# A change to a kernel

A Trainium2 kernel in raw Bass. Each change is traced through the code before it is run; then its result is given, and at the end why.

## The inputs

From the reference program:

~~~python
D_MODEL = 1024
BATCH = 1
SEQ = 512
DEPTH = 2
CHUNK = 64
Q_BLOCK = 128
EPS = 1e-6
MLA_HEADS = 6
MLA_Q_RANK = 256
MLA_KV_RANK = 128
MLA_NOPE = 64
MLA_ROPE = 32
MLA_V = 64
ROPE_THETA = 10000.0
DIFF_HEADS = 6
DIFF_QK = 32
DIFF_V = 2 * DIFF_QK
CH_HEADS = 4
CH_HD = 64
CH_LEFT = 8
CH_BAND = (CH_LEFT + 1) * CHUNK
REL_MAX = 256
N_REL = REL_MAX + CHUNK
MLA_WIDTH = MLA_HEADS * MLA_V
DIFF_WIDTH = DIFF_HEADS * DIFF_V
CH_WIDTH = CH_HEADS * CH_HD
MIX_WIDTH = MLA_WIDTH + DIFF_WIDTH + CH_WIDTH
IN_MLA = MLA_Q_RANK + MLA_KV_RANK + MLA_ROPE
IN_DIFF = 2 * DIFF_HEADS * 2 * DIFF_QK + DIFF_HEADS * DIFF_V
IN_CH = 3 * CH_WIDTH
IN_WIDTH = IN_MLA + IN_DIFF + IN_CH
D_FF = 2816
CONV_W = 3
HEAD_DIM = 64
ROT_DIM = HEAD_DIM // 4
ROPE_THETA_2 = 500000.0
A_Q_HEADS = 8
A_KV_HEADS = 2
A_WINDOW = 128
B_GROUPS = ((128, 1), (512, 4), (2048, 16))
N_B_GROUPS = 3
B_HEADS_PER_GROUP = 4
D_FF_2 = 4 * D_MODEL
PLE_DIM = 256
N_BRANCHES = 2
LN_EPS = 1e-5
B_W = B_HEADS * HEAD_DIM
def setup_inputs(seed=0):
    out = dict(first_inputs(seed))
    for name, value in second_inputs(seed + 1).items():
        if name != "x":
            out[name + "_2"] = value
    return out
def setup_inputs(seed=0):
    import zlib
    import numpy as np
    out = dict(_drawn_inputs(seed))
    spreads = {}
    factors = {'attn_norm': 3.848,
     'mla_q_norm': 8.0,
     'mla_kv_norm': 5.795,
     'diff_norm': 24.944,
     'mla_out_norm': 23.451,
     'chunk_out_norm': 26.044,
     'ffn_norm': 7.211,
     'ffn_conv_b': 6.729,
     'final_norm': 82.061,
     'b_gate_2': 114.825,
     'a_sink_2': 200.0,
     'b_ple_gate_2': 5.865}
    for name, (base, spread) in spreads.items():
        noise = np.random.default_rng([zlib.crc32(name.encode()), seed]).standard_normal(out[name].shape)
        drawn = base * np.exp(spread * noise) if base else spread * noise
        out[name] = __import__('jax').numpy.asarray(drawn.astype(out[name].dtype))
    for name, factor in factors.items():
        out[name] = (out[name] * factor).astype(out[name].dtype)
    return out
~~~

## The kernel

This version passes the check below. Parts that the changes do not touch are left out, as marked.

~~~python
import math
from contextlib import ExitStack
import numpy as np
import concourse.bass as bass
from concourse import mybir
F32 = mybir.dt.float32
F32R = mybir.dt.float32r
I32 = mybir.dt.int32
U8 = mybir.dt.uint8
ALU = mybir.AluOpType
ACT = mybir.ActivationFunctionType
AX = mybir.AxisListType
P = 128
S = 512
NTB = S // P
D = 1024
NC_ = D // P
# ... lines 18 to 24 left out
DIFF_H, DIFF_QK, DIFF_V = 6, 32, 64
CH_H, CH_HD, CHUNK, REL_MAX = 4, 64, 64, 256
# ... lines 27 to 32 left out
FF2_GROUPS = 4
# ... lines 34 to 52 left out
K2 = dict(wa=0, w0=384, w1=768, w2=896, cos=1024, sin=1536, sel=2048)
N_K2 = 2304
BANK = []
# ... lines 56 to 58 left out
USE = [BANK[:_i].count(BANK[_i]) for _i in range(len(BANK))]
class Seq:
    def __init__(self):
        self.unit = self.tile = self.part = self.vgrp = self.chunk = self.val = self.sq = self.norm = 0
# ... lines 63 to 74 left out
def build(nc, xt, weights, cols, k1, k2, relb, pos_row, pos_col, pt, out):
    ctx = ExitStack()
    with ctx:
        sem = lambda n: ctx.enter_context(nc.semaphore(n))
# ... lines 79 to 97 left out
        sq = [place(f"sq{i}", [P, S], F32, take(KB2)) for i in range(4)]
        rx = place("rx", [P, S], F32, take(KB2))
        tmp = [place(f"tmp{i}", [P, S], F32, take(KB2)) for i in range(3)]
# ... lines 101 to 107 left out
        bias = place("bias", [P, CH_H, S], F32, tab_at)
# ... lines 109 to 118 left out
        def carve(at, limit):
            pos = [at]
            def f(name, shape, dtype=F32):
                n = (4 * int(np.prod(shape[1:])) + 31) // 32 * 32
# ... lines 123 to 137 left out
        m_at = cm_at + 3 * KB2
        alibi = {}
        for b in range(2):
            two = [place(f"alibi{b}_{i}", [P, 1280], F32, m_at + i * 5120) for i in range(2)]
            last_one = place(f"alibi{b}_last", [P, 1280], F32, buf_at[b] + 8 * KB2)
# ... lines 143 to 149 stand in the diff
            c_ = carve(buf_at[b], buf_at[b] + 16 * KB2)
            mq[b] = [c_(f"mq{b}_{h}", [P, S]) for h in range(MLA_H)]
            mk[b] = [c_(f"mk{b}_{h}", [P, S]) for h in range(MLA_H)]
            cq[b] = [c_(f"cq{b}_{i}", [P, S]) for i in range(2)]
            ck[b] = [c_(f"ck{b}_{i}", [P, S]) for i in range(2)]
# ... lines 155 to 173 left out
        gate_s += [O2m(f"gate_o{i}", [P, S]) for i in range(4)]
        assert len(gate_s) == 2 * NC_
        O2p = carve(own_at, own_at + own)
        praw = O2p("praw", [P, 2, S])
        phi = O2p("phi", [P, 2, S], F32R)
# ... lines 179 to 184 stand in the diff
        rinv = lambda s: small[:, 48 + s % 16:49 + s % 16]
        esk = lambda s: small[:, 64 + s % 16:65 + s % 16]
        var = small[:, 80:112].rearrange("p (t w) -> p t w", w=8)
        sdv = small[:, 112:144].rearrange("p (t w) -> p t w", w=8)
        rst = small[:, 144:176].rearrange("p (t w) -> p t w", w=8)
# ... lines 190 to 196 left out
        def pcol(name, layer, j):
            c = COL[name, layer] + j
            if c < N_COLS:
                return col[:, c:c + 1]
            c += N_K2 - N_COLS
            return kc2[:, c:c + 1]
# ... lines 203 to 207 left out
        d_free = [sem(f"d_free{i}") for i in range(4)]
# ... lines 209 to 214 left out
        x_ready = sem("x_ready")
        val_ready = sem("val_ready")
        hi_ready = sem("hi_ready")
        lo_ready = sem("lo_ready")
        sq_ready = sem("sq_ready")
        sq_used = sem("sq_used")
        sum_done = sem("sum_done")
        x_summed = sem("x_summed")
# ... lines 223 to 229 left out
        act_step = sem("act_step")
        tab_ready = sem("tab_ready")
        tab_act = sem("tab_act")
        rope_done = sem("rope_done")
# ... lines 234 to 244 left out
        row_done = sem("row_done")
        row_ready = sem("row_ready")
        gate_ready = sem("gate_ready")
        wexp_in = sem("wexp_in")
        wexp = sem("wexp")
# ... lines 250 to 255 stand in the diff
                for qb in range(NTB):
                    n = P * (qb + 1)
                    maps = []
                    for m in range(2):
                        r = slice(64 * (h % 2) + 32 * m, 64 * (h % 2) + 32 * m + 32)
# ... lines 261 to 263 left out
                    slope = float(np.float32(2.0) ** np.float32(-8.0 * (h + 1) / DIFF_H))
                    ts.append(Task(maps, n, "diff", DIFF_QK ** -0.5, [vd[:, kb, h * 64:h * 64 + 64] for kb in range(qb + 1)],
                                   64 * (h % 2), dq[h // 2], qb, h % 2 == 0 and qb == 0, h % 2 == 1 and qb == NTB - 1,
                                   add=alibi[a][h][:, off:off + n], coef=-slope / DIFF_QK ** -0.5,
                                   alibi=DIFF_H * l + h + 1))
            for h in range(CH_H):
                for qb in range(NTB):
                    n = P * (qb + 1)
                    r = slice(64 * (h % 2), 64 * (h % 2) + 64)
                    ts.append(Task([(cq[b][h // 2][r, qb * P:(qb + 1) * P], ck[b][h // 2][r, 0:n])], n, "norm", CH_HD ** -0.5,
                                   [vc[:, kb, h * 64:h * 64 + 64] for kb in range(qb + 1)],
                                   64 * (h % 2), cq[b][h // 2], qb, h % 2 == 0 and qb == 0, h % 2 == 1 and qb == NTB - 1,
                                   add=bias[:, h, S - n:S]))
            for h in range(MLA_H):
                for qb in range(NTB):
                    n = P * (qb + 1)
                    ts.append(Task([(mq[b][h][0:MLA_QK, qb * P:(qb + 1) * P], mk[b][h][0:MLA_QK, 0:n])], n, "norm", MLA_QK ** -0.5,
                                   [vm[:, kb, h * 64:h * 64 + 64] for kb in range(qb + 1)],
                                   64 * (h % 2), mq[b][h - h % 2], qb, h % 2 == 0 and qb == 0, h % 2 == 1 and qb == NTB - 1,
                                   add=kc1[:, S - n:S]))
            return ts
        def tasks_2(l):
            ts = []
            for h in range(A_QH):
                for qb in range(NTB):
# ... lines 289 to 292 left out
                    ts.append(Task([(aq[h // 2][r, qb * P:(qb + 1) * P], ak[0 if kv == h % 2 else 1][r, k0 * P:k1_ * P])],
                                   n, "sink", HD ** -0.5, [v2[:, kb, kv * 64:kv * 64 + 64] for kb in range(k0, k1_)],
                                   64 * (h % 2), aq[h // 2], qb, h % 2 == 0 and qb == 0, h % 2 == 1 and qb == NTB - 1,
                                   add=kc2[:, K2["wa"] + off:K2["wa"] + off + n], sink=pcol("sink", l, h)))
            for g in range(B_G):
                for h in range(B_HG):
                    for qb in range(NTB):
# ... lines 300 to 306 left out
                        ts.append(Task([(bq[c][r, qb * P:(qb + 1) * P], bk[c][r, k0 * P:k1_ * P])], n, "raw", HD ** -0.5,
                                       [v2[:, kb, vo:vo + 64] for kb in range(k0, k1_)],
                                       64 * (h % 2), bq[c], qb, h % 2 == 0 and qb == 0, h % 2 == 1 and qb == NTB - 1,
                                       add=kc2[:, at:at + n], m=mb[:, g, qb, h:h + 1], d=db[:, g, qb, h:h + 1], g=g,
# ... lines 311 to 332 left out
        WBANK = (4, 5, 6, 7, 0, 1)
# ... lines 334 to 369 left out
        def _(pe):
            q = Seq()
            def product(out_ap, w, xx, first, last, need):
                if need is not None:
                    pe.wait_ge(lo_ready, need)
# ... lines 375 to 377 left out
            def tile(slot, bank, off, step, m, src, kcs, need, wait_unit=None, wait_free=None):
                if wait_unit is not None:
                    pe.wait_ge(w_split, wait_unit)
                if wait_free is not None:
                    pe.wait_ge(d_free[bank], wait_free)
# ... lines 383 to 388 left out
            def dense(n, src, nk, need=None, between=None):
                if need is not None and n > 1:
                    for j in range(2):
                        pe.wait_ge(w_split, q.unit + j + 1)
                        if USE[q.tile + j]:
                            pe.wait_ge(d_free[BANK[q.tile + j]], USE[q.tile + j])
                    for kc in range(nk):
                        if between and kc == between[0]:
                            between[1]()
                        pe.wait_ge(lo_ready, need + kc + 1)
# ... lines 399 to 411 left out
                def four(i, js):
                    for j in js:
                        free = USE[t0 + j]
                        tile((u0 + j) % 4, BANK[t0 + j], 0, P, P, src, kcs, need, i * 4 + (u0 + j + 1),
                             (i + free) if t0 >= 4 else (free if free else None)).then_inc(w_used, 1)
# ... lines 417 to 533 left out
            for l in range(L):
                a, b = in_buf[l], 1 - in_buf[l]
                A, B = (hi[a], lo[a]), (hi[b], lo[b])
# ... lines 537 to 548 left out
                def fill(it):
                    bank, slot = BANK[q.tile], q.unit % 4
# ... lines 551 to 589 left out
                    elif it == AT_READY:
# ... lines 591 to 594 left out
                        for b_ in (2, 3):
                            pe.wait_ge(d_free[b_], q.freed(b_))
                    elif it == AT_DIFF:
                        pe.wait_ge(d_free[bank], USE[q.tile])
                        pe.wait_ge(sq_ready, q.sq + 3)
# ... lines 600 to 603 left out
                        last.then_inc(sq_used, 3)
                        q.sq += 3
                        q.tile += 1
                    elif it == AT_CH:
                        pe.wait_ge(d_free[bank], USE[q.tile])
                        q.sq += 2
                        pe.wait_ge(sq_used, q.sq)
# ... lines 611 to 615 left out
                    elif it in (AT_OUT, AT_OUT2):
                        if it == AT_OUT:
                            pe.wait_ge(rs_ready, q.norm + 2)
                        for c in ((None, 0), (1, 2))[it == AT_OUT2]:
                            pe.wait_ge(d_free[BANK[q.tile]], USE[q.tile])
# ... lines 621 to 636 left out
                pe.wait_ge(sq_used, q.sq)
# ... lines 638 to 661 left out
            A, B = (hi[0], lo[0]), (hi[1], lo[1])
            M = (ohi, olo)
            def layer_norm():
                q.mu += NC_ - 1
                pe.wait_ge(x_summed, q.mu)
# ... lines 667 to 671 left out
                pe.wait_ge(sq_used, q.sq)
# ... lines 673 to 676 left out
            for l in range(L):
# ... lines 678 to 683 left out
                pe.wait_ge(rope_done, L * 7 + 17 * l + 5)
# ... lines 685 to 687 left out
                for k, src in enumerate((mb, db)):
                    for g in range(B_G):
                        bank = WBANK[3 * k + g]
# ... lines 691 to 697 left out
                for pair in range(2):
                    for g in range(B_G):
                        bank = WBANK[3 * pair + g]
# ... lines 701 to 704 left out
                pe.wait_ge(lo_ready, oneed + 6)
                for c in range(NC_):
                    tile(q.unit % 4, BANK[q.tile], 0, P, P, M, range(4), None, q.unit + 1, USE[q.tile]).then_inc(part_done, 1)
                    q.tile += 1
                    tile(q.unit % 4, BANK[q.tile], 4 * P, P, P, M, (4, 5), None, q.unit + 1, USE[q.tile]).then_inc(w_used, 1)
# ... lines 710 to 724 left out
                for r in range(2):
                    dense(4, A, NC_)
                    for j in range(4):
                        tile(q.unit % 4, BANK[q.tile], j * P, 4 * P, P, (phi, plo), (0, 1), pneed, q.unit + 1,
                             USE[q.tile]).then_inc(w_used if j == 3 else part_done, 1)
# ... lines 730 to 734 left out
        def _(dve):
# ... lines 736 to 738 left out
            def link(ins):
                step[0] += 1
                ins.then_inc(dve_step, 1)
                dve.wait_ge(dve_step, step[0])
            def tile_ready(last=True):
                if last:
                    dve.wait_ge(w_used, q.unit + 1)
                    q.unit += 1
                else:
                    dve.wait_ge(part_done, q.part + 1)
                    q.part += 1
            def free():
                b = d_free[BANK[q.tile]]
                q.tile += 1
                return b
            def low(src, dst, i):
                dve.wait_ge(hi_ready, q.chunk + 1)
                V.tensor_tensor(dst[1][:, i, :], src, dst[0][:, i, :].bitcast(F32), ALU.subtract).then_inc(lo_ready, 1)
                q.chunk += 1
            def produce(n, val, dst, at=0, where=None):
                where = where or (lambda i, k: tmp[k % 2][:, :])
                v0 = q.val
                for i in range(n + 1):
                    if i < n:
                        if i >= 2:
                            dve.wait_ge(lo_ready, q.chunk)
                        val(i, where(i, v0 + i)).then_inc(val_ready, 1)
# ... lines 766 to 784 stand in the diff
                    dve.wait_ge(hi_ready, q.chunk + 1)
                    V.scalar_tensor_tensor(out=dst[1][:, c, :], in0=x[:, c, :], scalar=gain(c), in1=dst[0][:, c, :].bitcast(F32),
                                           op0=ALU.mult, op1=ALU.subtract).then_inc(lo_ready, 1)
                    q.chunk += 1
                for c in range(NC_):
                    add_square(c)
            def factors(ranges, n_cols, eps, n_chunks, times=None):
                if n_chunks:
                    q.sq += n_chunks
                    dve.wait_ge(sq_used, q.sq)
# ... lines 795 to 797 left out
                for k, (c0, c1, n) in enumerate(ranges):
                    ins = V.tensor_scalar(var[:, :, c0:c1], ps[:, 4:8, c0:c1], 1.0 / n, eps, ALU.mult, ALU.add)
# ... lines 800 to 811 left out
            def attention(ts, slots, lam=None, side=None):
                n = len(ts)
                for it in range(n + 3):
                    if it < n:
                        t, pb = ts[it], slots(it)[0]
                        for m in range(len(t.maps)):
# ... lines 818 to 826 left out
                            V.tensor_tensor_reduce(out=p_ap, in0=s_ap, in1=t.more["add"], scale=1.0, scalar=-3.0e38,
                                                   op0=ALU.add, op1=ALU.max, accum_out=m_ap).then_inc(s_free, 1)
# ... lines 829 to 834 left out
                    if 1 <= it <= n:
# ... lines 836 to 840 left out
                        if t.kind == "diff":
# ... lines 842 to 845 left out
                            V.scalar_tensor_tensor(out=p0, in0=pb[(s + 1) % 6][:, 0:t.n], scalar=rinv(s + 1), in1=p0,
                                                   op0=ALU.mult, op1=ALU.add).then_inc(p_ready, 1)
# ... lines 848 to 858 left out
            swap8 = list(range(8, 16)) + list(range(8)) + list(range(16, 32))
# ... lines 860 to 890 left out
            def rope_96(t):
                if q.rope:
                    dve.wait_ge(rope_done, q.rope)
# ... lines 894 to 897 left out
                V.tensor_tensor(t[R, :], t[R, :], tmp[2][R, :], ALU.add).then_inc(rope_done, 1)
            def residual():
                for c in range(NC_):
                    tile_ready()
                    V.tensor_tensor(x[:, c, :], x[:, c, :], ps[:, BANK[q.tile], :], ALU.add).then_inc(free(), 1)
            kr = tmp[1]
            for l in range(L):
                a, b = in_buf[l], 1 - in_buf[l]
                A, B = (hi[a], lo[a]), (hi[b], lo[b])
# ... lines 907 to 915 left out
                V.reduce_sum(lamt[:, 0:2], tmp[2][:, 0:64].rearrange("p (a d) -> p a d", a=2), axis=AX.X).then_inc(tab_ready, 1)
                q.bca += 1
                dve.wait_ge(r_ready, l * 2 + 1)
                for i in range(6):
                    tile_ready()
                    scaled((dq + dk)[i][:, :], BANK[q.tile]).then_inc(free(), 1)
# ... lines 922 to 932 left out
                def side(it):
                    if it - 1 in FULL_END:
# ... lines 935 to 937 left out
                        scaled((cc + [kr] + cq[b] + ck[b])[i][r, :], BANK[q.tile], r).then_inc(free(), 1)
                        if i == 4:
                            dve.wait_ge(d_free[BANK[q.tile - 2]], USE[q.tile - 2] + 1)
                            rope_96(kr)
                    elif it == AT_STATS + 1:
                        q.sq += 3
                        dve.wait_ge(sq_used, q.sq)
                        sums = ps[:, BANK[q.tile], 0:8].rearrange("p (t w) -> p t w", w=2)
                        V.tensor_scalar(var[:, :, 0:1], sums[:, :, 0:1], 1.0 / 256, EPS, ALU.mult, ALU.add).then_inc(var_ready, 1)
                        V.tensor_scalar(var[:, :, 1:2], sums[:, :, 1:2], 1.0 / 128, EPS, ALU.mult, ALU.add).then_inc(free(), 1)
# ... lines 948 to 952 left out
                    elif it == AT_SPREAD + 1:
                        dve.wait_ge(bc_ready, q.norm)
                        for i in range(3):
                            gain = pcol("q_norm", l, i) if i < 2 else pcol("kv_norm", l, 0)
                            V.scalar_tensor_tensor(out=mval[i][:, :], in0=cc[i][:, :], scalar=gain, in1=ps[:, BANK[q.tile], :],
                                                   op0=ALU.mult, op1=ALU.mult).then_inc(free() if i else bc_used, 1)
                    elif it == AT_SPREAD + 3:
                        for i in range(3):
                            low(mval[i][:, :], (mhi, mlo), i)
                    elif AT_Q + 2 <= it < AT_Q + 2 + MLA_H:
                        t4 = q.tile
                        dve.wait_ge(d_free[BANK[t4]], USE[t4] + 1)
                        q.tile += 1
                        rope_96(mq[b][it - AT_Q - 2])
                        if it == AT_Q + 1 + MLA_H:
                            q.unit += 3
                            q.part += 4 + 3 + 3
                            q.tile += 3 + 4
# ... lines 971 to 981 stand in the diff
                        sums = ps[:, BANK[q.tile], 0:24].rearrange("p (t w) -> p t w", w=6)
                        V.tensor_scalar(var[:, :, 2:8], sums, 1.0 / 64, EPS, ALU.mult, ALU.add).then_inc(free(), 1)
                        sums = ps[:, BANK[q.tile], 0:4].rearrange("p (t w) -> p t w", w=1)
                        V.tensor_scalar(var[:, :, 1:2], sums, 1.0 / 256, EPS, ALU.mult, ALU.add).then_inc(free(), 1)
# ... lines 986 to 993 left out
                    elif it in (AT_OUT + 1, AT_OUT2 + 1):
                        dve.wait_ge(bc_ready, q.norm - (it == AT_OUT + 1))
                        for i in ((3, 4, 0), (1, 2))[it == AT_OUT2 + 1]:
                            V.scalar_tensor_tensor(out=outs[i][:, :], in0=outs[i][:, :], scalar=gains[i], in1=ps[:, BANK[q.tile], :],
                                                   op0=ALU.mult, op1=ALU.mult).then_inc(bc_used if i == 3 else free(), 1)
                outs = dq + cq[b] + [mq[b][0], mq[b][2], mq[b][4]]
# ... lines 1000 to 1006 stand in the diff
                    low(outs[i][:, :], A, i)
                dve.wait_ge(bc_ready, q.norm)
                def oval(i, o):
                    return V.scalar_tensor_tensor(out=o, in0=outs[5 + i][:, :], scalar=gains[5 + i], in1=ps[:, 4, :],
                                                  op0=ALU.mult, op1=ALU.mult)
                produce(3, oval, A, 5)
                for k in range(2):
                    link(V.memset(hb[k][:, 0:2], 0.0))
                residual()
                prep(lambda c: pcol("ffn_norm", l, c), B)
# ... lines 1017 to 1019 left out
                for g in FF1_GROUPS:
                    for c in range(g):
                        fc = ff + c
                        cw = lambda tap, j: pcol("conv", l, tap * 44 + j)
                        for k in range(2):
                            tile_ready()
                            scaled(hb[k][:, 2:S + 2], BANK[q.tile]).then_inc(free(), 1)
                        for k in range(2):
# ... lines 1028 to 1044 stand in the diff
                add_square(c)
            factors([(0, 1, D)], 1, EPS, 0)
            dve.wait_ge(bc_ready, q.norm)
            produce(NC_, lambda c, o: V.scalar_tensor_tensor(out=o, in0=x[:, c, :], scalar=pcol("final", 0, c), in1=ps[:, 4, :],
                                                             op0=ALU.mult, op1=ALU.mult),
                    (hi[0], lo[0]), where=lambda i, k: x[:, i, :])
            A, B = (hi[0], lo[0]), (hi[1], lo[1])
            cos2, sin2 = kc2[:, K2["cos"]:K2["cos"] + S], kc2[:, K2["sin"]:K2["sin"] + S]
            def layer_norm(l, which, last):
                g_, b_ = f"ln{which}_g", f"ln{which}_b"
# ... lines 1055 to 1059 left out
                for c in range(NC_):
                    V.tensor_tensor(x[:, c, :], x[:, c, :], ps[:, 3, :], ALU.add).then_inc(x_ready, 1)
                    q.x += 1
                    if c:
                        add_square(c - 1)
                add_square(NC_ - 1)
                factors([(0, 1, D)], 1, LN_EPS, 0)
                dve.wait_ge(bc_ready, q.norm)
                v0 = q.val
                for i in range(NC_ + 1):
                    if i < NC_:
                        if i >= 2:
                            dve.wait_ge(*((o_done, i - 1) if last else (lo_ready, q.chunk)))
                        V.scalar_tensor_tensor(out=tmp[(v0 + i) % 2][:, :], in0=x[:, i, :], scalar=pcol(g_, l, i),
                                               in1=ps[:, 4, :], op0=ALU.mult, op1=ALU.mult).then_inc(val_ready, 1)
                        q.val += 1
                    if i and not last:
                        dve.wait_ge(hi_ready, q.chunk + 1)
                        V.scalar_tensor_tensor(out=A[1][:, i - 1, :], in0=tmp[(v0 + i - 1) % 2][:, :], scalar=pcol(b_, l, i - 1),
                                               in1=A[0][:, i - 1, :].bitcast(F32), op0=ALU.add, op1=ALU.subtract).then_inc(lo_ready, 1)
                        q.chunk += 1
            dve.wait_ge(aux_in, 64 + 16 * L)
            for l in range(L):
                def rope_tile(dst, r):
                    tile_ready()
# ... lines 1085 to 1099 stand in the diff
                def dilated(it):
                    for j in range(N_ROPE):
                        if FILL_END[j] + 1 == it:
                            rope_tile((bq, bk)[j % 2][j // 2], B_RES[j // 4])
                attention(TASKS["2", l], slots_2, side=dilated)
                q.tile += N_GATE + N_CHAIN
                q.unit += N_GATE + N_CHAIN
                for c in range(4):
                    low(aq[c][:, :], (ohi, olo), c)
# ... lines 1109 to 1111 left out
                link(V.tensor_tensor(rowt[H4, :], m_[0][H4, :], m_[1][H4, :], ALU.max))
                link(V.tensor_tensor(rowt[H4, :], rowt[H4, :], m_[2][H4, :], ALU.max))
                for g in range(B_G):
                    V.tensor_tensor(m_[g][H4, :], m_[g][H4, :], rowt[H4, :], ALU.subtract).then_inc(wexp_in, 1)
                for g in range(B_G):
                    dve.wait_ge(wexp, 3 * l + g + 1)
                    link(V.tensor_tensor(d_[g][H4, :], d_[g][H4, :], m_[g][H4, :], ALU.mult))
                link(V.tensor_tensor(d_[0][H4, :], d_[0][H4, :], d_[1][H4, :], ALU.add))
                link(V.tensor_tensor(d_[0][H4, :], d_[0][H4, :], d_[2][H4, :], ALU.add))
# ... lines 1121 to 1123 left out
                for pair in range(2):
                    for g in range(B_G):
                        dve.wait_ge(wbc, 6 * l + 3 * pair + g + 1)
                        bank = WBANK[3 * pair + g]
# ... lines 1128 to 1130 left out
                    V.tensor_tensor(tmp[pair][:, :], bq[pair][:, :], bq[4 + pair][:, :], ALU.add).then_inc(val_ready, 1)
                for pair in range(2):
                    low(tmp[pair][:, :], (ohi, olo), 4 + pair)
                q.val += 2
                for c in range(NC_):
                    dve.wait_ge(lo_ready, q.chunk - 1)
                    o = tmp[q.val % 2]
                    for k in range(2):
                        dve.wait_ge(gate_ready, 2 * NC_ * l + 2 * c + k + 1)
                        tile_ready(last=(k == 1))
                        V.tensor_tensor((o, tmp[2])[k][:, :], gate_s[2 * c + k][:, :], ps[:, BANK[q.tile], :],
                                        ALU.mult).then_inc(free(), 1)
                    for k in (2, 1):
                        dve.wait_ge(d_free[BANK[q.tile - k]], USE[q.tile - k] + 1)
                    V.tensor_tensor(o[:, :], o[:, :], tmp[2][:, :], ALU.add).then_inc(val_ready, 1)
                    q.val += 1
                    low(o[:, :], B, c)
                for c in range(NC_):
                    tile_ready()
                    V.scalar_tensor_tensor(out=x[:, c, :], in0=x[:, c, :], scalar=ALPHA, in1=ps[:, BANK[q.tile], :],
                                           op0=ALU.mult, op1=ALU.add).then_inc(free(), 1)
                    dve.wait_ge(d_free[BANK[q.tile - 1]], USE[q.tile - 1] + 1)
                    add_x(c)
# ... lines 1154 to 1167 stand in the diff
                                               in1=ps[:, BANK[q.tile], :], op0=ALU.mult, op1=ALU.add).then_inc(free(), 1)
                dve.wait_ge(aux_in, 64 + 16 * (L + 1) + 16 * l)
                for c in range(2):
                    low(praw[:, c, :], (phi, plo), c)
                for r in range(2):
                    q.tile += 4
                    q.unit += 4
                    for j in range(4):
                        dve.wait_ge(d_free[BANK[q.tile - 4]], USE[q.tile - 4] + 1)
# ... lines 1177 to 1185 stand in the diff
                layer_norm(l, 2, l == L - 1)
        @block.scalar
        def _(act):
            q = Seq()
            A_ = nc.scalar.activation
# ... lines 1191 to 1195 left out
            act.dma_start(bias[:, 0:2, :], relb[0][:, 0:2, :]).then_inc(aux_in, 16)
            act.dma_start(bias[:, 2:4, :], relb[0][:, 2:4, :]).then_inc(aux_in, 16)
            def high(src, dst, i, **kw):
                A_(dst[0][:, i, :], src, ACT.Identity if kw else ACT.Copy, **kw).then_inc(hi_ready, 1)
            def split_high(n, dst, at=0, where=None):
                where = where or (lambda i, k: tmp[k % 2][:, :])
                for i in range(n):
                    q.val += 1
                    act.wait_ge(val_ready, q.val)
                    high(where(i, q.val - 1), dst, at + i)
            def square(src):
                if q.sq >= 4:
                    act.wait_ge(sq_used, q.sq - 3)
                A_(sq[q.sq % 4][:, :], src, ACT.Square).then_inc(sq_ready, 1)
                q.sq += 1
            def x_written(c):
                t = q.tile - NC_ + c
                act.wait_ge(d_free[BANK[t]], USE[t] + 1)
            def prep(gain, dst, ready=True):
                for c in range(NC_):
# ... lines 1216 to 1219 left out
                    A_(dst[0][:, c, :], x[:, c, :], ACT.Copy, scale=gain(c)).then_inc(hi_ready, 1)
                for c in range(NC_):
                    square(x[:, c, :])
            def root(n_cols):
                q.var += 1
                act.wait_ge(var_ready, q.var)
                A_(sdv[:, :, 0:n_cols], var[:, :, 0:n_cols], ACT.Sqrt).then_inc(sd_ready, 1)
            def tile_ready(last=True):
                if last:
                    act.wait_ge(w_used, q.unit + 1)
                    q.unit += 1
                else:
                    act.wait_ge(part_done, q.part + 1)
                    q.part += 1
            def free():
                b = d_free[BANK[q.tile]]
                q.tile += 1
                return b
            def take_values(dst, n_units, n, at, scale=None):
                q.unit += n_units
                act.wait_ge(w_used, q.unit)
                for tb in range(NTB):
                    kw = {"scale": rstx[:, tb:tb + 1]} if scale else {}
                    A_(dst[:, tb, at:at + n], ps[:, 4 + tb, 0:n], ACT.Copy, **kw).then_inc(v_free, 1)
            def attention(ts, slots, side=None):
                n = len(ts)
                for it in range(n + 3):
# ... lines 1247 to 1257 left out
                    if 0 <= it - 2 < n:
# ... lines 1259 to 1262 left out
                        A_(slots(it - 2)[1][t.id % 2][:, 0:t.n], ps[:, T_BANK[t.id % 2], 0:t.n], ACT.Copy).then_inc(pt_ready, 1)
                    if 0 <= it - 3 < n and ts[it - 3].last:
# ... lines 1265 to 1272 left out
                        else:
                            A_(t.oc[:, :], src, ACT.Copy).then_inc(o_free, 1)
# ... lines 1275 to 1282 left out
            for l in range(L):
                a, b = in_buf[l], 1 - in_buf[l]
                A, B = (hi[a], lo[a]), (hi[b], lo[b])
# ... lines 1286 to 1290 left out
                A_(rx[:, :], ps[:, 4, :], ACT.Copy).then_inc(r_ready, 1)
                tabs += 2
                act.wait_ge(tab_ready, tabs)
                A_(lamt[:, 2:4], lamt[:, 0:2], ACT.Exp).then_inc(tab_act, 1)
                if l == 0:
                    for qb in range(NTB):
# ... lines 1297 to 1299 left out
                        A_(dist[:, off:off + n], dist[:, off:off + n], ACT.Abs).then_inc(tab_act, 1)
                    tabs += 1
                    act.wait_ge(tab_ready, tabs)
                    A_(sin1[R, :], sin1[R, :], ACT.Sin).then_inc(tab_act, 1)
                    A_(cos1[R, :], cos1[R, :], ACT.Sin).then_inc(tab_act, 1)
# ... lines 1305 to 1313 left out
                def side(it):
                    if it % 4 == 2 and it < 4 * DIFF_H - 4:
                        slope_times_distance(it // 4 + 1)
                    if it == FULL_END[2] + 2:
                        for i in range(3):
                            act.wait_ge(d_free[BANK[q.tile + i]], USE[q.tile + i] + 1)
                            square(cc[i][:, :])
                        q.tile += 8
                    elif it == AT_STATS + 1:
                        act.wait_ge(d_free[BANK[q.tile]], USE[q.tile] + 1)
                        root(2)
                        q.tile += 1
                    elif it == AT_SPREAD + 2:
# ... lines 1327 to 1329 left out
                        for i in (1, 2):
                            act.wait_ge(d_free[BANK[q.tile]], USE[q.tile] + 1)
# ... lines 1332 to 1334 left out
                    elif AT_Q + 1 <= it < AT_Q + 1 + MLA_H:
                        h = it - AT_Q - 1
                        tile_ready(last=(h % 3 == 2))
                        A_(mq[b][h][0:MLA_QK, :], ps[0:MLA_QK, BANK[q.tile], :], ACT.Copy).then_inc(free(), 1)
                    elif AT_K + 1 <= it < AT_K + 4:
# ... lines 1340 to 1342 left out
                        A_(mk[b][2 * p2 + 1][0:64, :], ps[64:128, BANK[q.tile], :], ACT.Copy).then_inc(free(), 1)
                    elif AT_V + 1 <= it < AT_V + 1 + NTB:
                        tb = it - AT_V - 1
                        tile_ready(last=(tb == NTB - 1))
                        A_(vm[:, tb, :], ps[:, BANK[q.tile], 0:384], ACT.Copy).then_inc(free(), 1)
                        if tb == 0:
                            act.wait_ge(rope_done, 7 * l + 1)
                        for h in range(2 * tb, min(2 * tb + 2, MLA_H)):
                            A_(mk[b][h][R, :], kr[R, :], ACT.Copy).then_inc(kcopy, 1)
# ... lines 1352 to 1359 left out
                    elif it == AT_CH + 1:
                        q.tile += 2
                        act.wait_ge(d_free[BANK[q.tile - 1]], USE[q.tile - 1] + 1)
                        A_(sdv[:, :, 1:8], var[:, :, 1:8], ACT.Sqrt).then_inc(sd_ready, 1)
# ... lines 1364 to 1373 left out
                if l + 1 < L:
                    act.dma_start(bias[:, :, :], relb[l + 1]).then_inc(aux_in, 16)
                else:
                    act.dma_start(kc2[:, :], k2).then_inc(aux_in, 16)
                act.wait_ge(o_free, q.o)
                square(mq[b][4][:, :])
                for b_ in (2, 3):
                    act.wait_ge(d_free[b_], q.freed(b_))
                for i in range(5):
                    high((dq + cq[b])[i][:, :], A, i)
# ... lines 1384 to 1386 left out
                split_high(3, A, 5)
                q.tile += 8
                q.unit += 8
                prep(lambda c: pcol("ffn_norm", l, c), B)
# ... lines 1391 to 1393 left out
                A_(rx[:, :], ps[:, 4, :], ACT.Copy).then_inc(r_ready, 1)
                ff = 0
                for g in FF1_GROUPS:
                    for c in range(g):
                        fc = ff + c
                        for k in range(2):
                            j = fc + 22 * k
# ... lines 1401 to 1412 stand in the diff
            for c in range(NC_):
                x_written(c)
                square(x[:, c, :])
            root(1)
            q.norm += 1
            split_high(NC_, (hi[0], lo[0]), where=lambda i, k: x[:, i, :])
            A, B = (hi[0], lo[0]), (hi[1], lo[1])
            def layer_norm(l, which, last):
                b_ = f"ln{which}_b"
                for c in range(NC_):
                    q.x += 1
                    act.wait_ge(x_ready, q.x)
                    square(x[:, c, :])
                root(1)
                for c in range(NC_):
                    q.val += 1
                    act.wait_ge(val_ready, q.val)
                    src = tmp[(q.val - 1) % 2][:, :]
                    ins = A_(x[:, c, :], src, ACT.Identity, bias=pcol(b_, l, c))
# ... lines 1432 to 1435 left out
            for l in range(L):
                q.tile += 5
                q.unit += 5
                act.wait_ge(rope_done, 7 * L + 17 * l + 5)
                A_(ak[1][0:64, :], ak[0][64:128, :], ACT.Copy).then_inc(kcopy, 1)
                A_(ak[1][64:128, :], ak[0][0:64, :], ACT.Copy).then_inc(kcopy, 1)
# ... lines 1442 to 1445 left out
                def gate(j):
                    tile_ready()
                    A_(gate_s[j][:, :], ps[:, BANK[q.tile], :], ACT.Identity,
                       bias=pcol("b_gate", l, 8 * (j % 2) + j // 2)).then_inc(free(), 1)
# ... lines 1450 to 1454 left out
                for k in range(2):
                    for g in range(B_G):
                        act.wait_ge(row_done, 6 * l + 3 * k + g + 1)
                        dst, src = bk[3 * k + g][0:4, :], ps[0:4, WBANK[3 * k + g], :]
                        r = B_RES[g]
                        if g:
                            dst, src = dst.rearrange("p (i r) -> p r i", r=r), src.rearrange("p (r i) -> p r i", r=r)
                        A_(dst, src, ACT.Copy).then_inc(row_ready, 1)
# ... lines 1463 to 1465 left out
                for g in range(B_G):
                    act.wait_ge(wexp_in, 3 * l + g + 1)
                    A_(bk[g][0:4, :], bk[g][0:4, :], ACT.Exp, scale=HD ** -0.5).then_inc(wexp, 1)
                for j in range(N_GATE, 2 * NC_):
                    gate(j)
                for pair in range(2):
                    q.val += 1
                    act.wait_ge(val_ready, q.val)
                    high(tmp[pair][:, :], (ohi, olo), 4 + pair)
                for b in (2, 3):
                    act.wait_ge(d_free[b], q.freed(b))
                for c in range(NC_):
                    for k in range(2):
                        gs = gate_s[2 * c + k]
                        A_(gs[:, :], gs[:, :], ACT.Sigmoid).then_inc(gate_ready, 1)
# ... lines 1481 to 1483 left out
                    split_high(1, B, c)
                q.tile += 8
                q.unit += 8
                layer_norm(l, 1, False)
                act.dma_start(praw[:, :, :], pt[l]).then_inc(aux_in, 16)
# ... lines 1489 to 1496 stand in the diff
                for c in range(2):
                    high(praw[:, c, :], (phi, plo), c)
                for r in range(2):
                    for j in range(4):
                        tile_ready()
                        if r:
                            act.wait_ge(x_ready, q.x + j + 1)
                        A_(sq[j][:, :], ps[:, BANK[q.tile], :], ACT.Sigmoid, bias=pcol("b_ple", l, 4 * r + j)).then_inc(free(), 1)
# ... lines 1505 to 1509 left out
def weight_stream(a):
    units = []
    def unit(*parts):
        u = np.zeros((P, UNIT), np.float32)
# ... lines 1514 to 1589 left out
def constants():
    p, c = np.arange(P)[:, None], np.arange(S)[None]
    k1 = np.zeros((P, N_K1), np.float32)
    k1[:, 0:S] = np.where((c >= 384 + CHUNK) & (p < CHUNK), NEG, 0.0)
    k1[:, K1["ident"]:K1["ident"] + P] = np.eye(P)
# ... lines 1595 to 1598 left out
    inv = np.float32(10000.0) ** (-np.arange(half, dtype=np.float32) / np.float32(half))
    k1[64:96, K1["inv"]] = np.tile(inv, 2)
    k1[64:80, K1["sign"]] = -1
    k1[80:96, K1["sign"]] = 1
    k2 = np.zeros((P, N_K2), np.float32)
    c3 = np.arange(384)[None] - P
    k2[:, K2["wa"]:K2["wa"] + 384] = np.where(abs(p - c3) > 128, NEG, 0.0)
    k2[:, K2["w0"]:K2["w0"] + 384] = np.where(abs(p - c3) > 64, NEG, 0.0)
    c1 = np.arange(P)[None]
    k2[:, K2["w1"]:K2["w1"] + P] = np.where(abs(p - c1) > 64, NEG, 0.0)
    k2[:, K2["w2"]:K2["w2"] + P] = np.where((p - c1) % (B_DIL[2] // B_RES[2]) != 0, NEG, 0.0)
    inv = np.float32(500000.0) ** (-np.arange(0, 16, 2, dtype=np.float32) / np.float32(16))
    ang = (np.arange(S, dtype=np.float32)[:, None] * inv[None]).astype(np.float32)
    cos, sin = np.cos(ang.astype(np.float64)).T, np.sin(ang.astype(np.float64)).T
# ... lines 1613 to 1619 stand in the diff
            k2[2 * pair + h, at:at + 64] = 1
    return k1, k2
def kernel(**inputs):
    import concourse.bacc as bacc
    from concourse.bass_utils import run_bass_kernel_spmd
    a = {k: np.asarray(v) for k, v in inputs.items()}
    k1, k2 = constants()
    cols = parameter_columns(a)
    rel = np.clip(np.arange(P)[:, None] + 384 - np.arange(S)[None], -(CHUNK - 1), REL_MAX) + CHUNK - 1
    arrays = {
        "xt": np.ascontiguousarray(a["x"][0].T),
# ... lines 1631 to 1633 left out
        "k2": np.concatenate([k2, cols[:, N_COLS:]], axis=1),
        "relb": np.ascontiguousarray(a["chunk_rel_bias"][:, :, rel].transpose(0, 2, 1, 3)),
        "pos_row": np.ascontiguousarray(np.broadcast_to(a["positions"].reshape(1, S), (P, S))),
        "pos_col": np.ascontiguousarray(a["positions"].reshape(NTB, P).T),
        "pt": np.ascontiguousarray(a["p_2"][:, 0].transpose(0, 2, 1).reshape(L, 2, P, S).transpose(0, 2, 1, 3)),
# ... lines 1639 to 1645 left out
~~~

## The check

Each version is built for the chip and then run in the instruction-level simulator with its race detector on. The run must end, and the outputs must be finite and agree with the reference within bounds. A version can fail by a data race, a semaphore race, a deadlock, NaN or inf, wrong values, a read of memory that it has not written, or a refusal by the build. The simulator fills memory that was never written with NaN and refuses most reads of bytes that still belong to an earlier tile. The race detector takes semaphore waits and drains, with what follows from them, as order. Queue order serves between TensorE's matmuls and transposes, except in the row-tile case below; on another engine it does not order a compute instruction's write after an earlier compute instruction's read, whatever the distance. It also counts as data races, when nothing orders them, two engines on one PSUM bank and 32-partition quadrant, reads included; two matmuls from different row tiles of one tiling mode into one bank and quadrant; and two Pool instructions in which different Q7 cores both read or both write the same 16 partitions, the cores being counted from each operand's start partition. A wait on an engine's compute instruction covers its earlier compute instructions. Most reads of SBUF or PSUM bytes last written under another tensor's name are refused, padding included.

## Change 1, to the kernel above

~~~diff
--- before.py
+++ after.py
@@ -143,7 +143,6 @@
             alibi[b] = [two[h % 2] for h in range(DIFF_H - 1)] + [last_one]
         O1f = carve(own_at, own_at + own)
         hb = [O1f(f"hb{i}", [P, S + 2]) for i in range(2)]
-        cv = [O1f(f"cv{i}", [P, S]) for i in range(2)]
         gt = O1f("gt", [P, S])
         mq, mk, cq, ck, pr, pT = {}, {}, {}, {}, {}, {}
         for b in range(2):
@@ -179,6 +178,9 @@
         plo = O2p("plo", [P, 2, S], F32R)
         ps = ctx.enter_context(nc.psum_tensor("ps", [P, 8, 512], F32))
         S_BANK, T_BANK, O_BANK = (4, 5, 6), (7, 0), 1
+        cv = [ps[:, 4 + i, :] for i in range(2)]
+        fv = [ps[:, 6 + i, :] for i in range(2)]
+        acc = ps[:, 7, :]
         mx = lambda s: small[:, s % 16:s % 16 + 1]
         ngm = lambda s: small[:, 16 + s % 16:17 + s % 16]
         rsum = lambda s: small[:, 32 + s % 16:33 + s % 16]
@@ -250,6 +252,7 @@
         wrow = sem("wrow")
         wbc = sem("wbc")
         o_done = sem("o_done")
+        relu_done = sem("relu_done")
         def tasks_1(b, l):
             ts = []
             for h in range(DIFF_H):
@@ -766,19 +769,21 @@
                         q.val += 1
                     if i:
                         low(where(i - 1, v0 + i - 1), dst, at + i - 1)
-            def add_square(c):
+            def add_square(c, n=NC_):
                 q.sq += 1
                 dve.wait_ge(sq_ready, q.sq)
+                to, so_far = (rx[:, :] if n < NC_ or c == n - 1 else acc), (rx[:, :] if n < NC_ else acc)
                 if c == 1:
-                    V.tensor_tensor(rx[:, :], sq[(q.sq - 2) % 4][:, :], sq[(q.sq - 1) % 4][:, :], ALU.add).then_inc(sq_used, 2)
+                    V.tensor_tensor(to, sq[(q.sq - 2) % 4][:, :], sq[(q.sq - 1) % 4][:, :], ALU.add).then_inc(sq_used, 2)
                 elif c > 1:
                     dve.wait_ge(sq_used, q.sq - 1)
-                    V.tensor_tensor(rx[:, :], rx[:, :], sq[(q.sq - 1) % 4][:, :], ALU.add).then_inc(sq_used, 1)
+                    V.tensor_tensor(to, so_far, sq[(q.sq - 1) % 4][:, :], ALU.add).then_inc(sq_used, 1)
             def add_x(c):
                 if c:
                     if c > 1:
                         dve.wait_ge(x_summed, q.mu)
-                    V.tensor_tensor(rx[:, :], x[:, 0, :] if c == 1 else rx[:, :], x[:, c, :], ALU.add).then_inc(x_summed, 1)
+                    V.tensor_tensor(rx[:, :] if c == NC_ - 1 else acc, x[:, 0, :] if c == 1 else acc, x[:, c, :],
+                                    ALU.add).then_inc(x_summed, 1)
                     q.mu += 1
             def prep(gain, dst):
                 for c in range(NC_):
@@ -971,11 +976,11 @@
                     elif it == AT_CH - 1:
                         q.sq += 3
                         dve.wait_ge(sq_used, q.sq)
-                        add_square(0)
-                        add_square(1)
+                        add_square(0, 2)
+                        add_square(1, 2)
                     elif it == AT_MLA[1] + 1:
-                        add_square(0)
-                        add_square(1)
+                        add_square(0, 3)
+                        add_square(1, 3)
                     elif it == AT_CH + 1:
                         q.sums += 1
                         dve.wait_ge(sum_done, q.sums)
@@ -1000,7 +1005,7 @@
                 gains = ([pcol("diff_norm", l, i) for i in range(3)] + [pcol("ch_out", l, i) for i in range(2)]
                          + [pcol("mla_out", l, i) for i in range(3)])
                 attention(TASKS["1", l], slots_1(l), lamt[:, 4:5], side)
-                add_square(2)
+                add_square(2, 3)
                 low(outs[0][:, :], A, 0)
                 factors([(0, 1, 384)], 1, EPS, 0)
                 for i in range(1, 5):
@@ -1028,17 +1033,17 @@
                             q.aux += 1
                             dve.wait_ge(act_step, q.aux)
                             j = fc + 22 * k
-                            link(V.scalar_tensor_tensor(out=cv[k][:, :], in0=hb[k][:, 1:S + 1], scalar=cw(1, j), in1=cv[k][:, :],
+                            link(V.scalar_tensor_tensor(out=cv[k], in0=hb[k][:, 1:S + 1], scalar=cw(1, j), in1=cv[k],
                                                         op0=ALU.mult, op1=ALU.add))
-                            V.scalar_tensor_tensor(out=cv[k][:, :], in0=hb[k][:, 0:S], scalar=cw(0, j), in1=cv[k][:, :],
+                            V.scalar_tensor_tensor(out=cv[k], in0=hb[k][:, 0:S], scalar=cw(0, j), in1=cv[k],
                                                    op0=ALU.mult, op1=ALU.add).then_inc(tab_ready, 1)
                         q.aux += 1
                         dve.wait_ge(act_step, q.aux)
-                        o = tmp[q.val % 2]
+                        o = fv[q.val % 2]
                         dve.wait_ge(lo_ready, q.chunk - 1)
-                        V.tensor_tensor(o[:, :], gt[:, :], cv[0][:, :], ALU.mult).then_inc(val_ready, 1)
+                        V.tensor_tensor(o, gt[:, :], cv[0], ALU.mult).then_inc(val_ready, 1)
                         q.val += 1
-                        low(o[:, :], A, c)
+                        low(o, A, c)
                     ff += g
                     residual()
             for c in range(NC_):
@@ -1085,15 +1090,14 @@
                     bank = BANK[q.tile]
                     dve.wait_ge(rope_done, q.rope)
                     q.rope += 1
-                    link(V.stream_shuffle(tmp[0][:, :], ps[:, bank, :], swap8))
-                    V.tensor_tensor(tmp[1][:, :], ps[:, bank, :], cos2, ALU.mult).then_inc(free(), 1)
-                    link(V.tensor_tensor(tmp[0][:, :], tmp[0][:, :], sin2, ALU.mult))
-                    if r == 1:
-                        V.tensor_tensor(dst[:, :], tmp[1][:, :], tmp[0][:, :], ALU.add).then_inc(rope_done, 1)
-                    else:
-                        v = lambda t: t[:, :].rearrange("p (i r) -> p i r", r=r)
-                        V.tensor_tensor(dst[:, :].rearrange("p (r i) -> p i r", r=r), v(tmp[1]), v(tmp[0]),
-                                        ALU.add).then_inc(rope_done, 1)
+                    link(V.tensor_tensor(tmp[0][:, :], ps[:, bank, :], sin2, ALU.mult))
+                    V.tensor_tensor(tmp[2][:, :], ps[:, bank, :], cos2, ALU.mult).then_inc(free(), 1)
+                    link(V.stream_shuffle(tmp[1][:, :], tmp[0][:, :], swap8))
+                    to, a_, b_ = dst[:, :], tmp[2][:, :], tmp[1][:, :]
+                    if r > 1:
+                        to = to.rearrange("p (r i) -> p i r", r=r)
+                        a_, b_ = (v.rearrange("p (i r) -> p i r", r=r) for v in (a_, b_))
+                    V.tensor_tensor(to, a_, b_, ALU.add).then_inc(rope_done, 1)
                 for dst in aq + ak[0:1]:
                     rope_tile(dst, 1)
                 q.unit += 8
@@ -1154,14 +1158,14 @@
                 layer_norm(l, 1, False)
                 for g in range(FF2_GROUPS):
                     for c in range(8):
-                        dve.wait_ge(d_free[BANK[q.tile]], USE[q.tile] + 1)
-                        q.tile += 1
-                        q.unit += 1
-                        o = tmp[q.val % 2]
-                        dve.wait_ge(lo_ready, q.chunk - 1)
-                        V.tensor_tensor(o[:, :], sq[c % 4][:, :], sq[c % 4][:, :], ALU.mult).then_inc(val_ready, 1)
+                        tile_ready()
+                        o, bank = fv[q.val % 2], BANK[q.tile]
+                        dve.wait_ge(relu_done, 8 * (FF2_GROUPS * l + g) + c + 1)
+                        V.scalar_tensor_tensor(out=o, in0=ps[:, bank, :], scalar=0.0, in1=sq[c % 4][:, :],
+                                               op0=ALU.max, op1=ALU.mult).then_inc(free(), 1)
+                        dve.wait_ge(d_free[bank], USE[q.tile - 1] + 1)
                         q.val += 1
-                        low(o[:, :], B, c)
+                        low(o, B, c)
                     for c in range(NC_):
                         tile_ready()
                         V.scalar_tensor_tensor(out=x[:, c, :], in0=x[:, c, :], scalar=ALPHA if g == 0 else 1.0,
@@ -1177,9 +1181,9 @@
                         tile_ready(last=(j == 3))
                         bank = BANK[q.tile]
                         dve.wait_ge(x_ready, q.x)
-                        V.tensor_tensor(tmp[2][:, :], sq[j][:, :], ps[:, bank, :], ALU.mult).then_inc(free(), 1)
+                        V.tensor_tensor(cv[0], sq[j][:, :], ps[:, bank, :], ALU.mult).then_inc(free(), 1)
                         dve.wait_ge(d_free[bank], USE[q.tile - 1] + 1)
-                        V.tensor_tensor(x[:, 4 * r + j, :], x[:, 4 * r + j, :], tmp[2][:, :], ALU.add).then_inc(x_ready, 1)
+                        V.tensor_tensor(x[:, 4 * r + j, :], x[:, 4 * r + j, :], cv[0], ALU.add).then_inc(x_ready, 1)
                         q.x += 1
                         dve.wait_ge(x_ready, q.x)
                         add_x(4 * r + j)
@@ -1401,12 +1405,12 @@
                             act.wait_ge(d_free[BANK[q.tile]], USE[q.tile] + 1)
                             q.tile += 1
                             q.unit += 1
-                            A_(cv[k][:, :], hb[k][:, 2:S + 2], ACT.Identity, bias=pcol("conv", l, 3 * 44 + j),
+                            A_(cv[k], hb[k][:, 2:S + 2], ACT.Identity, bias=pcol("conv", l, 3 * 44 + j),
                                scale=pcol("conv", l, 2 * 44 + j)).then_inc(act_step, 1)
                         tabs += 2
                         act.wait_ge(tab_ready, tabs)
-                        A_(gt[:, :], cv[1][:, :], ACT.Silu).then_inc(act_step, 1)
-                        split_high(1, A, c)
+                        A_(gt[:, :], cv[1], ACT.Silu).then_inc(act_step, 1)
+                        split_high(1, A, c, where=lambda i, k: fv[k % 2])
                     ff += g
                     q.tile += 8
                     q.unit += 8
@@ -1489,8 +1493,11 @@
                 for g in range(FF2_GROUPS):
                     for c in range(8):
                         tile_ready()
-                        A_(sq[c % 4][:, :], ps[:, BANK[q.tile], :], ACT.Relu).then_inc(free(), 1)
-                        split_high(1, B, c)
+                        A_(sq[c % 4][:, :], ps[:, BANK[q.tile], :], ACT.Relu).then_inc(relu_done, 1)
+                        act.wait_ge(d_free[BANK[q.tile]], USE[q.tile] + 1)
+                        q.tile += 1
+                        q.val += 1
+                        high(fv[(q.val - 1) % 2], B, c)
                     q.tile += 8
                     q.unit += 8
                 act.wait_ge(aux_in, 64 + 16 * (L + 1) + 16 * l)
@@ -1613,7 +1620,7 @@
     k2[:, K2["cos"]:K2["cos"] + S] = 1
     for b in (0, 64):
         k2[b:b + 16, K2["cos"]:K2["cos"] + S] = np.concatenate([cos, cos])
-        k2[b:b + 16, K2["sin"]:K2["sin"] + S] = np.concatenate([-sin, sin])
+        k2[b:b + 16, K2["sin"]:K2["sin"] + S] = np.concatenate([sin, -sin])
     for pair in range(2):
         for h in range(2):
             at = K2["sel"] + pair * P + h * 64
~~~

### Trace

1. The diff in order.
 - `cv` leaves the `O1f` carve, so `gt` moves down in SBUF.
 - `cv[0], cv[1]` become PSUM banks 4 and 5, `fv[0], fv[1]` banks 6 and 7, and `acc` bank 7.
 - A new semaphore `relu_done`.
 - `add_square` gains `n`; for n = 8 the running sum lives in `acc` and the last sum goes to `rx`. `add_x` does likewise.
 - The attention `side` calls pass n = 2 or 3, and `add_square(2, 3)` follows attention.
 - FF1: `cv[k]` as PSUM operands, product in `fv[q.val % 2]`.
 - `rope_tile`: multiply by `sin2` first, shuffle after; `tmp[2]` holds the cosine part.
 - FF2 on Vector: one `scalar_tensor_tensor` from PSUM incrementing `free()`, in place of a product incrementing `val_ready`.
 - PLE: `cv[0]` replaces `tmp[2]`.
 - FF1 on Scalar: `cv`, `fv`. FF2 on Scalar: Relu increments `relu_done`, then a wait on `d_free`, `q.val += 1`, and `high`.
 - The sine table changes sign.

2. Operands. The Trainium skill's PSUM page gives a Vector instruction at most one tensor input from PSUM.
 - `cv` updates take `hb` and `cv`. The FF1 product takes `gt` and `cv[0]`. `low` takes `fv` and the SBUF high part.
 - FF2 takes the tile bank and `sq`. PLE takes `sq` and the tile, then `x` and `cv[0]`. `acc` sums take `acc` with `sq` or `x`.
 - Each has one. All of the new PSUM buffers are fp32 and one bank wide, so the 4-byte write rule holds.

3. `add_square` by hand.
 - n = 8: c = 0 only waits; c = 1 writes `acc`; c = 2..6 go acc to acc after `sq_used`, which the previous sum incremented; c = 7 reads `acc` and writes `rx`.
 - n = 2, c = 1: `rx`. n = 3: c = 1 gives `rx`, c = 2 gives rx + sq to `rx`. The attention period therefore never touches bank 7 through `acc`, where `T_BANK` is live.
 - `add_x`: c = 1 gives x0 + x1 to `acc`; c = 2..6 wait `x_summed`; c = 7 goes to `rx`. The sums are right.

4. Could another engine be in bank 7 during these sums? Dense tiles use `BANK`, which indexes the four `d_free` semaphores, hence banks 0 to 3. The value products use banks 4 to 7, but the PE lines ordering them after the norm sums are left out. On Vector the scaled tiles wait `r_ready`, and six tiles over at most four banks cannot be finished before some are freed. If the values follow those six, as `take_values` with its `rstx` scale suggests, they follow the norm. No conflict appears in the printed lines.

5. FF1, one trip.
 - Scalar writes bank 4 (`act_step`), then bank 5. Vector waits `act_step` for k = 0 and works in bank 4 while Scalar writes bank 5, which is another bank.
 - Scalar waits `tab_ready` for both before Silu reads bank 5. Vector waits `act_step` before reading `cv[0]`.
 - Scalar rewrites bank 4 only after `split_high` has waited `val_ready`, which the reader of `cv[0]` increments.
 - `fv`: `high` follows `val_ready`, `low` follows `hi_ready`. The rewrite of the same bank two trips later follows `wait_ge(lo_ready, q.chunk - 1)`.
 - Scalar's first write of bank 4 after its own `rx` copy waits on `d_free` from `scaled`. The Vector wait on `r_ready` for this phase falls in a left-out line.

6. `rope_tile`. Old rows 0..7: x[8..15] times -sin. New: row 8+i is multiplied by -sin, and `swap8` brings it to row i. Rows 8..15 get x[0..7] times sin. These are equal values. The write of `tmp[2]` precedes the linked shuffle, and the wait on the shuffle covers it before the final add. The next tile's `rope_done` wait covers reads of `tmp[1]` and `tmp[2]`.

7. FF2, trip c.
 - Scalar: `tile_ready`, Relu into `sq[c % 4]`, `relu_done`, then a wait for `d_free` at USE + 1.
 - Vector: `tile_ready`, `relu_done` at 8(4l + g) + c + 1, product into `fv`, `free()`, and its own wait on that `d_free`.
 - The two readers of the tile bank are ordered by `relu_done`. `high` follows the product through `d_free`; `low` follows `hi_ready`.
 - The removed `lo_ready` wait: `low(c)` reads `fv[0]`, and c + 2 rewrites it. The wait on the product of c + 1 covers `low(c)`, which is earlier on Vector. Closed.

8. The other thing removed in FF2 is `.then_inc(val_ready, 1)`. Does the count follow? Vector keeps `q.val += 1` after the product, and Scalar has `q.val += 1` of its own. No line of the new FF2 increments `val_ready`. Over 4 groups of 8, `q.val` gains 32 on each engine and the semaphore gains 0.

9. Who waits on it next? Let `val_ready` and both `q.val` be v on entering FF2 of l = 0. After FF2 they are v and v + 32.
 - The PLE section as printed on Vector increments `d_free`, `x_ready`, `x_summed` and those inside `low`; none is `val_ready`.
 - `layer_norm(0, 2, False)` on Scalar: `q.val += 1`, then `act.wait_ge(val_ready, q.val)`, that is v + 33.
 - Vector: i = 0 makes v + 1. i = 1 makes v + 2, then `dve.wait_ge(hi_ready, q.chunk + 1)`.
 - That `hi_ready` must come from Scalar's `layer_norm`, after its wait for v + 33. Vector is the producer and stands still at v + 2.

10. Could a surplus in `val_ready` hide it? Every printed increment is paired with one step of `q.val`: `produce`, FF1, `layer_norm`, the two pair sums, the gate loop. A surplus of 31 or more would have made the earlier handoffs vacuous. Nor can left-out Scalar lines help, since in the old code they stood against 32 real increments. The stall stands.

11. PLE. `cv[0]` in bank 4 is written, then the `d_free` wait orders the read. The `x_ready` wait after the add orders the next rewrite. Nothing fails there before step 9.

12. Weighing. No race is found in the new PSUM buffers, and the rope algebra holds. The certain fault is the missing `val_ready` credit: on every schedule, at the second layer norm of the second network's first layer, Scalar should wait for v + 33 while Vector waits for Scalar at v + 2. A deadlock is the forecast. The remaining doubt is a bank conflict earlier, behind left-out PE lines.

Verdict before the run: it deadlocks (chance of passing: 3 in 100).

### Result

The version deadlocked.

~~~text
DeadlockException: Deadlock detected!
simulate(): machine quiescent with 65 timeline(s) still parked — deadlock:
  core 0 I-10386: parked on SemWait { wait: SyncWait { sync_type: semaphore, id: 128, ant_name: Some("lo_ready"), wait_mode: sem_ge_imm, wait_value: Some(163), wait_reg: None }, receive_overhead_ns: 29 }
  core 0 I-104
~~~

## Trying a fix

Step 9 found it: 162 chunks precede `layer_norm(0, 2, False)`, so the parked `lo_ready` wait for 163 needs its first; the message is cut at `I-104`. Count and semaphore must advance together. FF2 already synchronises through `d_free`, so dropping both `q.val` steps and indexing `fv` by `c` suffices.

~~~diff
--- before.py
+++ after.py
@@ -1160,10 +1160,9 @@
                     for c in range(8):
                         tile_ready()
-                        o, bank = fv[q.val % 2], BANK[q.tile]
+                        o, bank = fv[c % 2], BANK[q.tile]
                         dve.wait_ge(relu_done, 8 * (FF2_GROUPS * l + g) + c + 1)
                         V.scalar_tensor_tensor(out=o, in0=ps[:, bank, :], scalar=0.0, in1=sq[c % 4][:, :],
                                                op0=ALU.max, op1=ALU.mult).then_inc(free(), 1)
                         dve.wait_ge(d_free[bank], USE[q.tile - 1] + 1)
-                        q.val += 1
                         low(o, B, c)
                     for c in range(NC_):
@@ -1497,6 +1496,5 @@
                         act.wait_ge(d_free[BANK[q.tile]], USE[q.tile] + 1)
                         q.tile += 1
-                        q.val += 1
-                        high(fv[(q.val - 1) % 2], B, c)
+                        high(fv[c % 2], B, c)
                     q.tile += 8
                     q.unit += 8
~~~

With both `q.val` counts left at v through FF2, Scalar waits for v + 1 in `layer_norm`, which Vector supplies. Both engines pick the same `fv` bank from `c`, and eight trips per group keep the alternation across groups. The later `tmp` choice still uses equal counts on both engines. The remaining risk is a race the stall hid, in the rest of the second norm or the next layer's banks; the printed waits close those examined. Chance of passing: 85 in 100.

The patched version passed the check.

The run confirms the repair: FF2 no longer steps `q.val`, and the check ends without a deadlock or a race; the patched version was not run on a chip. The patch cures the fault and gives up nothing of the change. The try's "162 chunks" rests on a left-out line, likely a first prep of eight chunks in each layer of the first network. No further place to mend shows in the printed lines.

## Why change 1 failed

The rule is the code's own: a wait needs as many increments as it counts. Before the change FF2's Vector product ended in `.then_inc(val_ready, 1)`, which matched the `q.val` step on Vector and the one that `split_high` takes on Scalar. A chip would hang as well; the Trainium skill's debugging page lists unsatisfiable semaphore waits as a cause of hangs.

The trace in hindsight. The forecast was right. Steps 8 and 9 decided it, and step 10's surplus of 31 recounts correctly, 33 less 2. Steps 4 and 5 rested on left-out lines: who is in bank 7 around the sums, and Vector's `r_ready` wait before FF1. The patched version keeps those PSUM buffers and passed with the race detector on, so the simulator found no conflict there, and the doubt in step 12 is settled for the check. The trace did not foresee the printed wait, the stalled `lo_ready` reader; it named the Scalar and Vector waits behind it.

To carry over. When a handoff moves from one semaphore to another, find every counter that stood for the old one, here `q.val` on both engines, and check that the next wait that uses it counts no more increments than remain; a wait that counts fewer may pass too early.
